# A change to a kernel

A Trainium2 kernel in raw Bass. Each change is traced through the code before it is run; then its result is given, and at the end why.

## The inputs

From the reference program:

~~~python
D_MODEL = 2048
BATCH = 1
SEQ = 256
DEPTH = 1
CHUNK = 64
Q_BLOCK = 128
N_MIXERS = 3
RMS_EPS = 1e-6
SB_HEADS = 16
SB_HEAD_DIM = D_MODEL // SB_HEADS
HG_HEADS = 16
HG_KEY_DIM = D_MODEL // HG_HEADS
HG_VAL_DIM = D_MODEL // HG_HEADS
HG_WIDTH = HG_HEADS * HG_KEY_DIM
MLA_HEADS = 16
MLA_NOPE = 128
MLA_ROPE = 64
MLA_V = 128
MLA_Q_RANK = 768
MLA_KV_RANK = 512
ROPE_THETA = 10000.0
D_FF = 4 * D_MODEL
MIX_WIDTH = D_MODEL
POOL_WIDTH = MIX_WIDTH // 2
POOL_WINDOWS = (2, 4, 8, 16)
POOL_GROUPS = len(POOL_WINDOWS)
POOL_GROUP_DIM = POOL_WIDTH // POOL_GROUPS
NSA_HEADS = 16
NSA_HEAD_DIM = (MIX_WIDTH - POOL_WIDTH) // NSA_HEADS
NSA_KV_GROUPS = 4
NSA_Q_PER_KV = NSA_HEADS // NSA_KV_GROUPS
KV_WIDTH = NSA_KV_GROUPS * NSA_HEAD_DIM
N_BRANCH = 3
CMP_BLOCK = 32
CMP_STRIDE = 16
CMP_HIDDEN = 256
SEL_BLOCK = 64
N_SEL = 8
WINDOW = 512
FORCE_SCORE = 1e4
IN_SPLITS = (POOL_WIDTH, NSA_HEADS * NSA_HEAD_DIM) + (KV_WIDTH,) * 6 + (NSA_HEADS * N_BRANCH,)
REL_BUCKETS = 32
def setup_inputs(seed=0):
    out = dict(first_inputs(seed))
    for name, value in second_inputs(seed + 1).items():
        if name != "x":
            out[name + "_2"] = value
    return out
def setup_inputs(seed=0):
    import zlib
    import numpy as np
    out = dict(_drawn_inputs(seed))
    spreads = {}
    factors = {'mix_norm_w_2': 2.977,
     'q_norm_w_2': 8.0,
     'k_norm_w_2': 8.0,
     'cmp_k_pos_2': 5.661,
     'cmp_k_b1_2': 35.467,
     'cmp_v_b1_2': 64.0,
     'pool_scale_2': 8.637,
     'ffn_norm_w_2': 16.879,
     'ple_norm_w_2': 64.0,
     'rel_bias_2': 2.975,
     'cmp_v_pos_2': 8.0}
    for name, (base, spread) in spreads.items():
        noise = np.random.default_rng([zlib.crc32(name.encode()), seed]).standard_normal(out[name].shape)
        drawn = base * np.exp(spread * noise) if base else spread * noise
        out[name] = __import__('jax').numpy.asarray(drawn.astype(out[name].dtype))
    for name, factor in factors.items():
        out[name] = (out[name] * factor).astype(out[name].dtype)
    return out
~~~

## The kernel

This version passes the check below. Parts that the changes do not touch are left out, as marked.

~~~python
from contextlib import ExitStack
import numpy as np
import concourse.bass as bass
from concourse import mybir
P = 128
F32 = mybir.dt.float32
U32 = mybir.dt.uint32
ALU = mybir.AluOpType
ACT = mybir.ActivationFunctionType
AX_X = mybir.AxisListType.X
S = 256
D = 2048
MT = S // P
KC = D // P
# ... lines 15 to 20 left out
TRI_W = 384
# ... lines 22 to 27 left out
WIN_REST = 48
WIN_BLOCKS = (2, 3, 4, 5, 6, 7, 0, 1)
PH, NK, TOPK = 8, 128, 16
SLOTS = PH * TOPK
# ... lines 32 to 49 left out
def win_width(n):
    return WIN_REST if WIN_BLOCKS[n] == 7 else 512
# ... lines 52 to 61 left out
def host_constants():
    k, q = np.arange(P)[:, None], np.arange(P)[None, :]
    ident = (k == q).astype(np.float32)
    tri = (k >= q).astype(np.float32)
    ones = np.ones((P, P), np.float32)
# ... lines 67 to 69 left out
    iota = np.broadcast_to(np.arange(TOPK, dtype=np.float32), (P, TOPK))
    cst = np.concatenate([ident, tri, ones, flip, neg, iota], axis=1)
# ... lines 72 to 79 left out
    for y in range(511):
        rel = 255 - y
        if rel < 0:
            onehot[32, y] = 1.0
        elif rel < 16:
            onehot[rel, y] = 1.0
        else:
            large = 16 + int(np.float32(np.log(np.float32(rel) / np.float32(16))) / np.float32(np.log(128 / 16)) * np.float32(16))
            onehot[min(large, 31), y] = 1.0
    onehot[32, 511] = 1.0
    return {"cst": np.ascontiguousarray(cst), "band": np.ascontiguousarray(band), "onehot": onehot}
def build(nc, a, out, line_dram):
    with ExitStack() as ctx:
        def sem(name):
            return ctx.enter_context(nc.semaphore(name))
        placed = [(nc.sbuf_base + 63) // 64 * 64]
        def place(name, cols, dt=F32, offset=None):
            at_ = placed[0] if offset is None else offset
            if offset is None:
                placed[0] += (4 * cols + 31) // 32 * 32
            t = nc.alloc_sbuf_tensor_at(name, [P, cols], dt, offset=at_)
            return t, at_
        F32R = mybir.dt.float32r
        raw, raw_at = place("raw", 4 * 2048)
        wh, wh_at = place("wh", 4 * 1024, F32R)
        wl, _ = place("wl", 4 * 1024, F32R)
        vrows, _ = place("vrows", 16384, offset=raw_at)
        mrows, _ = place("mrows", 8192, offset=wh_at)
        Ah, ah_at = place("Ah", KC * S, F32R)
        Al, al_at = place("Al", KC * S, F32R)
        eacc, _ = place("eacc", MT * D, offset=ah_at)
        best, _ = place("best", KC * S, offset=al_at)
        big, big_at = place("big", 16384)
        hTh, _ = place("hTh", 32 * S, F32R, offset=big_at)
        hTl, _ = place("hTl", 32 * S, F32R, offset=big_at + 4 * 32 * S)
        x_res, _ = place("x_res", MT * D)
# ... lines 116 to 122 stand in the diff
        ms = place("ms", MT)[0]
        rt = place("rt", MT)[0]
        rstd = place("rstd", MT)[0]
        ss_y = place("ss_y", MT * NT)[0]
        rsq1 = place("rsq1", MT)[0]
        rfin = place("rfin", MT)[0]
        rmix = place("rmix", MT)[0]
        relb = place("relb", 16)[0]
        qnw = place("qnw", DK)[0]
        knw = place("knw", DK)[0]
        psc, b1c, posT = gT[:, 80:88], gT[:, 88:92], gT[:, 92:124]
        gates = place("gates", MT * WIN_REST)[0]
        opened_gates = place("opened_gates", MT * WIN_REST)[0]
        nrm = place("nrm", 3 * 64)[0]
        idx = gbc[:, 0:MT * SLOTS].bitcast(U32)
        gts = gbc[:, MT * SLOTS:2 * MT * SLOTS]
        idxc = place("idxc", GROUPS * EG, U32)[0]
        hcur = place("hcur", GROUPS * EG)[0]
        hgel = place("hgel", GROUPS * EG)[0]
        wcur = place("wcur", GROUPS * EG)[0]
        banks = [ctx.enter_context(nc.psum_tensor(f"bank{b}", [P, 512], F32)) for b in range(8)]
        ident, tri, ones, flip = (cst[:, n * P:(n + 1) * P] for n in range(4))
        neg = cst[:, 4 * P:4 * P + TRI_W]
        iota16 = cst[:, 4 * P + TRI_W:]
        def v3(t, o, x, y):
            return t[:, o:o + x * y].rearrange("p (x y) -> p x y", x=x)
        raw_half = [v3(raw, h * 1024, 2, 512) for h in range(8)]
        whv = [v3(wh, s * 1024, 2, 512) for s in range(4)]
        whf = [v3(wh[:, :].bitcast(F32), s * 1024, 2, 512) for s in range(4)]
        wlv = [v3(wl, s * 1024, 2, 512) for s in range(4)]
        Ahf = v3(Ah[:, :].bitcast(F32), 0, KC, S)
        hThf = hTh[:, :].bitcast(F32)
        xr = v3(x_res, 0, MT, D)
        tm = v3(tmp, 0, MT, D)
        Ah_v, Al_v = v3(Ah, 0, KC, S), v3(Al, 0, KC, S)
# ... lines 158 to 163 stand in the diff
        U = v3(big, 0, MT, POOL_W)
        qn = big[:, 2048:4096].rearrange("p (m j r l d) -> p m j r l d", m=MT, j=2, r=R, l=2)
        qn3 = v3(big, 2048, MT * 16, DK)
        qTa = v3(big, 4096, 8, S)
        kvc = v3(big, 6144, MT, 512)
        kn = big[:, 7168:8192].rearrange("p (b m c) -> p b m c", b=2, m=MT)
        kn3 = v3(big, 7168, 16, DK)
        vn = big[:, 8192:9216].rearrange("p (b m c) -> p b m c", b=2, m=MT)
        kTn = big[:, 9216:10240].rearrange("p (b j s) -> p b j s", b=2, j=2)
        TB = v3(big, 10240, 16, TRI_W)
        cT = v3(big, 9216, G, S)
        gw = big[0:WIN_REST, 1536:1792]
        hc = big[:, 3072:3584].rearrange("p (v h c) -> p v h c", v=2, h=2)
        Vcm = v3(big, 3584, G, DK)
        kcB = v3(big, 3840, 2, 2 * CPAD)
        kc2 = v3(big, 3968, 2, DK)
        flat = tmp[:, :].rearrange("p (l g c) -> p l g c", l=CMP_L, g=G)
        mixT = v3(gbc, 0, 8, S)
        csc = big[:, 0:512].rearrange("p (l q r j c) -> p l q r j c", l=2, q=MT, r=R, j=2)
        csc3 = v3(big, 0, 32, CPAD)
        cex3 = v3(big, 512, 32, CPAD)
        Pc = big[:, 1024:2048].rearrange("p (q r g c) -> p q r g c", q=MT, r=R, g=G)
        Pc3 = v3(big, 1024, 8, P)
        sA = [v3(tmp, n * 512, 2, S) for n in range(4)]
        pA = [v3(tmp, 2048 + n * 512, 4, P) for n in range(2)] + [v3(big, 2048 + n * 512, 4, P) for n in range(2)]
        ob = v3(big, 6144, MT, POOL_W)
        ot = v3(big, 3072, 8, DK)
        PcT = v3(tmp, 3072, 8, P)
        sk, skT = v3(big, 0, 16, P), v3(big, 2048, 16, P)
        qp = [v3(big, n * 1024, 4, S) for n in range(2)]
        scm = [[v3(big, 4096 + m * 1024 + j * 512, 4, P) for j in range(2)] for m in range(MT)]
        scm2 = [v3(big, 6144 + m * 512, 4, P) for m in range(MT)]
        scr = [[v3(eacc, 3072 + j * 512, 4, P) for j in range(2)],
               [v3(eacc, 1024 + j * 512, 4, P) for j in range(2)],
               [v3(eacc, 2048 + j * 512, 4, P) for j in range(2)]]
        HH = PH // 2
        SH = HH * TOPK
        early = (v3(big, 8192, 4, P), v3(big, 8704, 2, 256), v3(big, 9216, 2, 256), v3(big, 9728, 2 * TOPK, TOPK))
        scr_b = v3(best, 3584, 4, P)
        blocks = ((0, 0, 2), (0, 2, 2), (0, 4, 4), (1, 0, 4), (1, 4, 4))
        late = (v3(best, 0, 4, P), v3(best, 512, HH, 256), v3(best, 1536, HH, 256), v3(best, 2560, SH, TOPK))
        topv = [v3(gbc, 512 + m * 512, 16, TOPK) for m in range(MT)]
        topi = [v3(gbc, 768 + m * 512, 16, TOPK).bitcast(U32) for m in range(MT)]
        topf = v3(gbc, 1536, 8, TOPK)
        bv = v3(gbc, 1664, HH, TOPK)
        bp = v3(gbc, 1728, HH, TOPK).bitcast(U32)
        pq = v3(gbc, 1792, HH, TOPK).bitcast(U32)
# ... lines 211 to 232 left out
        hi_done = sem("hi_done")
        split_done = sem("split_done")
        parts_used = sem("parts_used")
        a_hi = sem("a_hi")
        o_hi = sem("o_hi")
        rmix_ready = sem("rmix_ready")
        misc_landed = sem("misc_landed")
        w2_landed = sem("w2_landed")
        h_squared = sem("h_squared")
        h_hi = sem("h_hi")
        acc_evac = [sem("acc_evac0"), sem("acc_evac1")]
        aux_done = sem("aux_done")
        aux_evac = [sem(f"aux_evac{b}") for b in range(4)]
        cst_landed = sem("cst_landed")
        gain_landed = sem("gain_landed")
        x_landed = [sem(f"x_landed{n}") for n in range(NT)]
        diag_made = sem("diag_made")
        rbc_summed = sem("rbc_summed")
        rbc_ready = sem("rbc_ready")
        small_landed = sem("small_landed")
        gbc_landed = sem("gbc_landed")
        oh_landed = sem("oh_landed")
        line_stored = sem("line_stored")
        tb_landed = sem("tb_landed")
        sk_landed = sem("sk_landed")
        ple_landed = sem("ple_landed")
        sq_done = sem("sq_done")
        ms_ready = sem("ms_ready")
        rt_ready = sem("rt_ready")
        x2_ready = sem("x2_ready")
        mask_row = sem("mask_row")
        first_gain = sem("first_gain")
        gains_turned = sem("gains_turned")
        gains_taken = sem("gains_taken")
        w_done = sem("w_done")
        act_link = sem("act_link")
# ... lines 269 to 274 stand in the diff
        qk_norm = sem("qk_norm")
        pads_ready = sem("pads_ready")
        flat_ready = sem("flat_ready")
        head_ms = sem("head_ms")
        head_rt = sem("head_rt")
        kc_ready = sem("kc_ready")
        cmp_shift = sem("cmp_shift")
        cmp_exp = sem("cmp_exp")
        pc_ready = sem("pc_ready")
        lg_done = sem("lg_done")
        s_ready = sem("s_ready")
        e_ready = sem("e_ready")
        turned = sem("turned")
        p_ready = sem("p_ready")
        co_done = sem("co_done")
        co_taken = [sem("co_taken0"), sem("co_taken1")]
        pv_done = sem("pv_done")
        o_added = sem("o_added")
        o_split = sem("o_split")
        scm_moved = sem("scm_moved")
        best_shift = sem("best_shift")
        best_exp = sem("best_exp")
        idx_ready = sem("idx_ready")
        diag_ready = [sem(f"diag_ready{g}") for g in range(GROUPS)]
        idx_copied = sem("idx_copied")
        u_landed = [sem(f"u_landed{g}") for g in range(GROUPS)]
        v_landed = [sem(f"v_landed{g}") for g in range(GROUPS)]
        dots_done = [sem(f"dots_done{g}") for g in range(GROUPS)]
        gelu_done = [sem(f"gelu_done{g}") for g in range(GROUPS)]
        v_done = [sem(f"v_done{g}") for g in range(GROUPS)]
        peer_added = sem("peer_added")
        x0_turned = sem("x0_turned")
        x0_hi = sem("x0_hi")
        x0_lo = sem("x0_lo")
        x1_turned = sem("x1_turned")
        x1_hi = sem("x1_hi")
# ... lines 311 to 320 left out
        def aux(k):
            return banks[4 + k % 4]
# ... lines 323 to 331 left out
        def _(sp):
            def unit(j, q, dst, src, wait=True, d=0):
                if wait:
                    sp.wait_ge(split_done, 8 * j + 2 * q + 2 + d * 8)
                sp.dma_start(dst, src).then_inc(w_landed[q], 16)
# ... lines 337 to 341 left out
            for n in range(NT):
                cols = slice(n * 512, n * 512 + 512)
                sp.dma_start(xr[:, :, cols], a["x"].rearrange("(m p) d -> p m d", p=P)[:, :, cols]).then_inc(x_landed[n], 16)
# ... lines 345 to 355 left out
            for n in range(8):
                job(J_WIN + n, a["w_in"], WIN_BLOCKS[n] * 512, width=win_width(n))
                if n == 0:
                    for v, name in enumerate(("cmp_k_w2", "cmp_v_w2")):
                        sp.dma_start(v3(cst, P + v * P, 2, DK), a[name].rearrange("(h p) d -> p h d", p=P)
                                     ).then_inc(w2_landed, 16)
                    sp.wait_ge(x2_ready, 8)
                    sp.dma_start(gbc[0:33, 512:1024], a["onehot"]).then_inc(oh_landed, 16)
                if n == 2:
                    wait_aux_evac(sp, X["line"])
                    sp.dma_start(line_dram, gbc[0:16, 0:512]).then_inc(line_stored, 16)
                if n in (3, 4):
                    sp.wait_ge(line_stored, 16)
                    for f0 in range(8 * (n - 3), 8 * (n - 3) + 8, 4):
                        sp.dma_start(TB[:, f0:f0 + 4, :], bass.AP(line_dram.tensor, f0 * 512, [[1, P], [512, 4], [1, TRI_W]])
# ... lines 371 to 376 left out
            sp.wait_ge(parts_used, used(J_WIN + 7))
            sp.dma_start(v3(mrows, 0, 8, 256), a["pool_w"].rearrange("g (c p) d -> p (g c) d", p=P)
                         ).then_inc(misc_landed, 16)
            sp.dma_start(mrows[:, 2048:2048 + 4 * TRI_W], a["band"].rearrange("p g t -> p (g t)")
# ... lines 381 to 386 left out
            sp.wait_ge(parts_used, used(J_WOUT))
            sp.dma_start(sk, a["peer_sub_keys"].rearrange("h b k d -> k (h b) d")).then_inc(sk_landed, 16)
# ... lines 389 to 391 left out
            sp.wait_ge(dots_done[GROUPS - 1], EG * per)
            for c in range(2):
                sp.dma_start(plew[c], a["ple_w_proj"][c * P:(c + 1) * P, :].rearrange("p (k s) -> p k s", k=KC)
                             ).then_inc(ple_landed, 16)
            sp.dma_start(pin, a["p"].rearrange("(m p) d -> p m d", p=P)).then_inc(ple_landed, 16)
            rows = a["ple_w_gate"].rearrange("(c p) n -> p c n", p=P)
            sp.wait_ge(u_landed[GROUPS - 1], 16 * EG * MT * per)
            for q in range(4):
                if q % 2 == 0:
                    sp.wait_ge(v_done[q // 2], MT * per * EG + EG)
# ... lines 402 to 404 left out
            for n in range(NT):
                for m in range(MT):
                    parts = 2 if n == NT - 1 and m == MT - 1 else 1
                    for h in range(parts):
                        cols = slice(n * 512 + h * 256, n * 512 + h * 256 + 512 // parts)
                        sp.wait_ge(out_ready, 2 * n + m + 1 + h)
                        sp.dma_start(out[m * P:(m + 1) * P, cols], xf[m][:, cols]).then_inc(stored, 16)
            sp.wait_ge(stored, 16 * (NT * MT + 1))
        @block.scalar
        def _(act):
# ... lines 415 to 420 left out
            act.dma_start(cst[:, :], a["cst"]).then_inc(cst_landed, 16)
# ... lines 422 to 441 left out
            def conv(j, hq, d=0, width=512):
                act.wait_ge(w_landed[hq // 2], landed(j, hq // 2, d))
                act.wait_ge(parts_used, 8 * j + hq + 1 + d * 8)
                nc.scalar.copy(whv[hq % 4][:, :, 0:width], raw_half[hq][:, :, 0:width]).then_inc(hi_done, 1)
            def first(j, d=0, width=512):
                for hq in range(4):
                    conv(j, hq, d, width)
# ... lines 449 to 476 left out
            def weights_exp(g):
                wait_aux_evac(act, X["sb"] + 12 * g + 7)
                nc.scalar.activation(at, at, ACT.Exp).then_inc(at_ready, 1)
            def outputs_hi(g):
                for h in range(4):
                    k = X["sb"] + 12 * g + 8 + h
                    act.wait_ge(aux_done, k + 1)
                    nc.scalar.copy(O_[0][:, 4 * g + h, :], aux(k)[:, 0:S]).then_inc(o_hi, 1)
            def softplus_log(g):
                wait_aux_evac(act, X["sb"] + 12 * g + 3)
                nc.scalar.activation(ee, zm, ACT.Abs).then_inc(soft_ready, 1)
                act.wait_ge(soft_ready, 3 * g + 1)
                nc.scalar.activation(ee, ee, ACT.Exp, scale=-1.0).then_inc(soft_ready, 1)
                act.wait_ge(soft_ready, 3 * g + 2)
                nc.scalar.activation(ee, ee, ACT.Ln, bias=1.0).then_inc(soft_ready, 1)
            def values_evac(g):
                va = A_QKV + 3 * g + 2
                act.wait_ge(parts_used, used(J_QKV + 3 * g + 2))
                for m in range(MT):
                    nc.scalar.activation(V[:, m, :], banks[2 * (va % 2) + m][:, :], ACT.Copy, scale=rstd[:, m:m + 1]
                                         ).then_inc(acc_evac[va % 2], 1)
            for g in range(SB_GROUPS):
                jq = J_QKV + 3 * g
                if g:
                    values_evac(g - 1)
                    weights_exp(g - 1)
                for hq in range(4, 8):
                    if g == 0 and hq < 6:
                        for n in range(2 * hq - 8, 2 * hq - 6):
                            tile_squares(n, ss, spare[n])
                    conv(jq, hq)
                if g:
                    outputs_hi(g - 1)
                else:
                    root(0)
                first(jq + 1)
# ... lines 513 to 519 stand in the diff
                second(J_WO + n)
                if n == 0:
                    outputs_hi(3)
                else:
                    take_tile("norm1", 1, n - 1)
                first(J_WO + n + 1)
                wait_acc_evac(act, A_WO + n)
                tile_squares(n, ss, spare[n])
            act.sem_inc(h_ready, 2)
            for half, (j1, j2, a1, a2) in enumerate(((J_W1, J_W2, A_W1, A_W2), (J_W1B, J_W2B, A_W1B, A_W2B))):
                for n in range(8):
                    second(j1 + n, between=(lambda: take_tile("norm1", 1, 3)) if half + n == 0 else None, at=5)
                    first(j1 + n + 1)
                    act.wait_ge(parts_used, used(j1 + n))
                    act.wait_ge(h_ready, 8 * half + n + 1)
                    z = tmp[:, n % 2 * 1024:n % 2 * 1024 + 1024]
                    for b in range(2):
                        nc.scalar.activation(z[:, b * 512:b * 512 + 512], banks[2 * (n % 2) + b][:, :], ACT.Relu
                                             ).then_inc(acc_evac[n % 2], 1)
                    act.wait_ge(h_squared, 8 * half + n + 1)
                    nc.scalar.copy(hTh[:, n * 1024:n * 1024 + 1024], z).then_inc(h_hi, 1)
                for n in range(NT):
                    for kq in range(2):
                        second(j2 + 2 * n + kq)
                        if half and n and kq == 0:
                            take_tile("norm2", 2, n - 1)
                        first(j2 + 2 * n + kq + 1)
                    if half:
                        wait_acc_evac(act, a2 + n)
                        tile_squares(n, ss)
                        act.wait_ge(x2_ready, 2 * n + 2)
                        tile_squares(n, ss_y)
            def scaled_copy(dst, src, m):
                return nc.scalar.activation(dst, src, ACT.Copy, scale=rmix[:, m:m + 1])
            def take_queries(u0):
                for u in range(u0, u0 + 2):
                    k = X["qt"] + u
                    act.wait_ge(aux_done, k + 1)
                    nc.scalar.copy(qTa[:, 2 * u:2 * u + 2, :], aux(k)[:, :].rearrange("p (c s) -> p c s", c=2)
# ... lines 559 to 563 left out
            for n in range(8):
# ... lines 565 to 574 left out
                if n < 7:
                    for hq in range(4):
                        conv(J_WIN + n + 1, hq, width=win_width(n + 1))
                        if n == 6 and hq == 0:
                            k = X["gt"]
                            act.wait_ge(aux_done, k + 1)
                            for m in range(MT):
                                opened = nc.scalar.activation(opened_gates[:, m * WIN_REST:(m + 1) * WIN_REST],
                                                              aux(k)[:, m * WIN_REST:(m + 1) * WIN_REST],
# ... lines 584 to 592 left out
                if blk == 7:
                    nc.scalar.copy(gw, ps[0][0:WIN_REST, 0:S]).then_inc(acc_evac[n % 2], 2)
                else:
                    for m in range(MT):
                        if blk < 2:
                            scaled_copy(U[:, m, blk * 512:blk * 512 + 512], ps[m][:, :], m).then_inc(acc_evac[n % 2], 1)
                        elif blk < 4:
# ... lines 600 to 603 left out
                        elif blk == 4:
# ... lines 605 to 640 left out
            def take_turned(u):
# ... lines 642 to 645 left out
                nc.scalar.copy(pA[u % 4][:, 0:n, :], banks[4 + turn_use(u) % 2][:, 0:n * P].rearrange(
                    "p (n s) -> p n s", n=n)).then_inc(p_ready, 1)
            def out_hi(g):
                act.wait_ge(turned, out_turn_use(g) + 1)
                nc.scalar.copy(Ah_v[:, 8 + 2 * g:10 + 2 * g, :], banks[4 + out_turn_use(g) % 2][:, :].rearrange(
# ... lines 651 to 654 left out
            for n in range(2):
                nc.scalar.copy(ob[:, 0, n * 512:n * 512 + 512], banks[n][:, :]).then_inc(co_taken[0], 1)
# ... lines 657 to 682 left out
            def take_scores(j, homes):
                for m in range(MT):
                    k = X["psc"] + 2 * j + m
                    act.wait_ge(aux_done, k + 1)
                    nc.scalar.copy(homes[m], aux(k)[:, :].rearrange("p (h k) -> p h k", h=4)).then_inc(aux_evac[k % 4], 1)
            for j in range(4):
# ... lines 689 to 698 left out
                if j < 3:
                    first(J_WQ + j + 1)
# ... lines 701 to 703 left out
                for b in range(2):
                    nc.scalar.copy(qp[j % 2][:, 2 * b:2 * b + 2, :], banks[2 * (j % 2) + b][:, :].rearrange(
                        "p (f s) -> p f s", f=2)).then_inc(acc_evac[j % 2], 1)
            nc.scalar.copy(scr_b, scm[0][1]).then_inc(scm_moved, 1)
            nc.scalar.copy(eacc[:, 3072:4096], big[:, 5120:6144]).then_inc(scm_moved, 1)
            for m in range(MT):
                nc.scalar.copy(scr[1 + m][0], scm2[m]).then_inc(scm_moved, 1)
# ... lines 711 to 729 left out
            def take_projected(m):
                for n in range(NT):
                    act.wait_ge(pp_done, 4 + 4 * m if m else n + 1)
                    nc.scalar.copy(pp[m][:, n * 512:n * 512 + 512], banks[(n + 1) % 4][:, :]).then_inc(pp_taken, 1)
# ... lines 734 to 743 left out
            for i in range(5):
# ... lines 745 to 748 left out
                elif i == 1:
                    for n in range(NT):
                        gate_hi(0, n, banks[n], x0_turned, x0_hi)
                elif i == 2:
# ... lines 753 to 758 left out
            first(J_GATE)
            for n in range(NT):
                gate_hi(1, n, banks[4 + n], x1_turned, x1_hi)
            for n in range(NT):
# ... lines 763 to 766 left out
                if n < 3:
                    first(J_GATE + n + 1)
# ... lines 769 to 786 left out
        def _(dve):
# ... lines 788 to 799 left out
            def conv(j, hq, d=0, width=512):
                split_jobs = j - (j > J_CMP)
                dve.wait_ge(hi_done, 8 * split_jobs + hq + 1 + d * 8)
                V_.tensor_tensor(wlv[hq % 4][:, :, 0:width], raw_half[hq][:, :, 0:width], whf[hq % 4][:, :, 0:width],
                                 ALU.subtract).then_inc(split_done, 1)
            def first(j, d=0, width=512):
                for hq in range(4):
                    conv(j, hq, d, width)
# ... lines 808 to 812 left out
            def take_tile(name, gain, h0, n):
                for c in range(4 * n, 4 * n + 4):
# ... lines 815 to 817 left out
                    lo = V_.scalar_tensor_tensor(Al_v[:, c, :], aux(k)[:, (c % 2) * S:(c % 2 + 1) * S],
                                                 gT[:, 16 * gain + c:16 * gain + c + 1], Ahf[:, c, :],
                                                 ALU.mult, ALU.subtract)
# ... lines 821 to 862 left out
            def log_weights(g):
                for h in range(4):
                    k = X["sb"] + 12 * g + 4 + h
                    dve.wait_ge(aux_done, k + 1)
                    V_.tensor_tensor(at[:, h, :], zm[:, h, :], aux(k)[:, 0:TRI_W], ALU.subtract
                                     ).then_inc(aux_evac[k % 4], 1)
            def take_outputs(g):
                for h in range(4):
                    k = X["sb"] + 12 * g + 8 + h
                    dve.wait_ge(o_hi, 4 * g + h + 1)
                    at_ = slice((4 * g + h) * S, (4 * g + h + 1) * S)
                    hi = slice(1024 + (4 * g + h) * S, 1024 + (4 * g + h + 1) * S)
                    V_.tensor_tensor(tmp_r[:, at_], aux(k)[:, 0:S], hTlf[:, hi], ALU.subtract).then_inc(aux_evac[k % 4], 1)
            def masked_logits(g):
                for h in range(4):
                    k = X["sb"] + 12 * g + h
                    dve.wait_ge(aux_done, k + 1)
                    V_.tensor_tensor(zm[:, h, :], aux(k)[:, 0:TRI_W], neg, ALU.add).then_inc(aux_evac[k % 4], 1)
            for g in range(SB_GROUPS):
                jq = J_QKV + 3 * g
                if g:
                    log_weights(g - 1)
                second(jq)
                if g:
                    take_outputs(g - 1)
                else:
                    row_factors()
                first(jq + 1)
                rows = rbc[:, :].unsqueeze(1).broadcast_to((P, 2, S))
                qa, ka = A_QKV + 3 * g, A_QKV + 3 * g + 1
                dve.wait_ge(parts_used, used(jq))
                for b in range(2):
                    V_.scalar_tensor_tensor(qT[:, 2 * b:2 * b + 2, :], banks[2 * (qa % 2) + b][:, :].rearrange(
                        "p (h s) -> p h s", h=2), SB_SCALE, rows, ALU.mult, ALU.mult).then_inc(acc_evac[qa % 2], 1)
                second(jq + 1)
                first(jq + 2)
                dve.wait_ge(parts_used, used(jq + 1))
                for b in range(2):
                    V_.tensor_tensor(kT[:, 2 * b:2 * b + 2, :], banks[2 * (ka % 2) + b][:, :].rearrange(
                        "p (h s) -> p h s", h=2), rows, ALU.mult).then_inc(acc_evac[ka % 2], 1)
# ... lines 903 to 909 stand in the diff
                if n == 0:
                    take_outputs(3)
                else:
                    take_tile("norm1", 1, H_NORM1, n - 1)
                first(J_WO + n + 1)
                add_tile(used(J_WO + n), A_WO + n, n)
            for half, (j1, j2, a1, a2) in enumerate(((J_W1, J_W2, A_W1, A_W2), (J_W1B, J_W2B, A_W1B, A_W2B))):
                for n in range(8):
                    second(j1 + n, between=(lambda: take_tile("norm1", 1, H_NORM1, 3)) if half + n == 0 else None, at=5)
                    first(j1 + n + 1)
                    wait_acc_evac(dve, a1 + n)
                    h = tmp[:, n % 2 * 1024:n % 2 * 1024 + 1024]
                    V_.tensor_tensor(h, h, h, ALU.mult).then_inc(h_squared, 1)
                    if half + n == 0:
                        dve.wait_ge(sq_done, 16)
                        link(V_.tensor_reduce(rsq1[:, :], v3(ss, 0, MT, NT), AX_X, ALU.add))
                        link(V_.tensor_scalar(rsq1[:, :], rsq1[:, :], 1.0 / D, EPS, ALU.mult, ALU.add))
                        link(V_.reciprocal(rsq1[:, :], rsq1[:, :]))
                    dve.wait_ge(h_hi, 8 * half + n + 1)
                    cols = slice(n * 1024, n * 1024 + 1024)
                    V_.tensor_tensor(hTl[:, cols], h, hThf[:, cols], ALU.subtract).then_inc(h_ready, 1)
                for n in range(NT):
                    for kq in range(2):
                        second(j2 + 2 * n + kq)
                        if half and n and kq == 0:
                            take_tile("norm2", 2, H_NORM2, n - 1)
                        first(j2 + 2 * n + kq + 1)
                    add_scaled_tile(used(j2 + 2 * n + 1), a2 + n, n, rsq1)
                    if half:
                        if n == 0:
                            dve.wait_ge(gbc_landed, 16)
                        dve.wait_ge(sq_done, 16 + 4 * n + 2)
                        cols = slice(n * 512, n * 512 + 512)
                        for m in range(MT):
                            V_.tensor_tensor(xr[:, m, cols], xr[:, m, cols], gbc[:, cols], ALU.mult).then_inc(x2_ready, 1)
            def final_and_mix_norms():
# ... lines 946 to 976 left out
            for n in range(8):
                for hq in range(4, 8):
# ... lines 979 to 1010 left out
                    if n == 7 and hq == 7:
                        k = X["gr"]
                        dve.wait_ge(aux_done, k + 1)
                        V_.tensor_copy(gates[:, :], aux(k)[:, 0:MT * WIN_REST]).then_inc(aux_evac[k % 4], 1)
# ... lines 1015 to 1035 left out
            def pool_lo(g):
# ... lines 1037 to 1039 left out
                for c in range(2 * g, 2 * g + 2):
                    lo = V_.scalar_tensor_tensor(Al_v[:, c, :], aux(k)[:, (c % 2) * S:(c % 2 + 1) * S], psc[:, c:c + 1],
                                                 Ahf[:, c, :], ALU.mult, ALU.subtract)
# ... lines 1043 to 1082 left out
            V_.tensor_tensor(csc3, csc3, nrm[:, 0:32].unsqueeze(2).broadcast_to((P, 32, CPAD)), ALU.subtract
# ... lines 1084 to 1092 left out
            gv = gates[:, :].rearrange("p (m j l r b) -> p m j l r b", m=MT, j=2, l=2, r=R)
# ... lines 1094 to 1127 left out
            def group_out(gq):
# ... lines 1129 to 1132 left out
                g0 = q * WIN_REST + 12 * g
                gate = gates[:, g0:g0 + 12].rearrange("p (r t) -> p t r", t=3)[:, 1:3, :]
# ... lines 1135 to 1145 left out
            def out_lo(g):
                dve.wait_ge(a_hi, H_MIX + 8 + 2 * g + 2)
                V_.tensor_tensor(Al_v[:, 8 + 2 * g:10 + 2 * g, :], banks[4 + out_turn_use(g) % 2][:, :].rearrange(
                    "p (c s) -> p c s", c=2), Ahf[:, 8 + 2 * g:10 + 2 * g, :], ALU.subtract).then_inc(o_split, 1)
# ... lines 1150 to 1194 left out
            def pair_sums(block, cand):
# ... lines 1196 to 1199 left out
                for h in range(nh):
                    last = V_.tensor_tensor(cand[:, h, :].rearrange("p (i j) -> p i j", i=TOPK),
                                            t4[:, h, 0, :].unsqueeze(2).broadcast_to((P, TOPK, TOPK)),
                                            t4[:, h, 1, :].unsqueeze(1).broadcast_to((P, TOPK, TOPK)), ALU.add)
# ... lines 1204 to 1222 left out
            def pair_keys(block, part, op, arg, res, oh):
                nh = blocks[block][2]
                ns = nh * TOPK
# ... lines 1226 to 1228 left out
                link(V_.tensor_tensor(oh[:, 0:ns], pf[:, 0:ns].unsqueeze(2).broadcast_to((P, ns, TOPK)),
                                      iota16.unsqueeze(1).broadcast_to((P, ns, TOPK)), ALU.is_equal))
                oh4 = oh[:, 0:ns, :].rearrange("p (h k) t -> p h k t", h=nh)
                for h in range(nh):
                    last = V_.tensor_tensor(oh4[:, h], oh4[:, h], f4[:, h, part, :].unsqueeze(1).broadcast_to(
                        (P, TOPK, TOPK)), ALU.mult)
                link(last)
                link(V_.tensor_reduce(res[:, 0:ns], oh[:, 0:ns], AX_X, ALU.add))
            def expert_numbers(block):
                m, h0, nh = blocks[block]
                ns = nh * TOPK
                at_ = m * SLOTS + h0 * TOPK
# ... lines 1241 to 1243 left out
                V_.tensor_tensor(bv[:, 0:nh], bv[:, 0:nh], bs[:, 0:nh].unsqueeze(2).broadcast_to((P, nh, TOPK)),
                                 ALU.subtract).then_inc(best_shift, 1)
            def expert_weights(block):
# ... lines 1247 to 1250 left out
                at_ = m * SLOTS + h0 * TOPK
                link(V_.tensor_tensor(gts[:, at_:at_ + nh * TOPK].rearrange("p (h k) -> p h k", h=nh), bv[:, 0:nh],
                                      bs[:, 2 * HH:2 * HH + nh].unsqueeze(2).broadcast_to((P, nh, TOPK)), ALU.mult))
# ... lines 1254 to 1287 left out
            def route(step):
# ... lines 1289 to 1295 left out
                elif piece == 0:
                    best_keys(m, 2 * h0, scores[0], work)
                elif piece == 1:
# ... lines 1299 to 1301 left out
                elif piece == 3:
                    first_pairs(block, cand, candw)
                elif piece == 4:
                    second_pairs(block, candw)
                elif piece == 5:
                    pair_keys(block, 0, ALU.logical_shift_right, 4, i1, oh)
                elif piece == 6:
                    pair_keys(block, 1, ALU.bitwise_and, 15, i2, oh)
                    expert_numbers(block)
                elif piece == 7:
# ... lines 1312 to 1331 left out
            def gate_lo(m, n, bank, hi_, lo_):
                dve.wait_ge(hi_, 4 * n + 4)
                for c in range(4):
                    kc = 4 * n + c
                    lo = V_.scalar_tensor_tensor(Al_v[:, kc, m * P:(m + 1) * P], bank[:, c * P:(c + 1) * P],
                                                 gT[:, 64 + kc:65 + kc], Ahf[:, kc, m * P:(m + 1) * P],
                                                 ALU.mult, ALU.subtract)
# ... lines 1339 to 1381 left out
            for i in range(5):
# ... lines 1383 to 1387 left out
                elif i == 1:
# ... lines 1389 to 1391 left out
                elif i == 2:
                    dve.wait_ge(p_turned, 1)
                    V_.tensor_copy(pT, banks[0][:, :].rearrange("p (n s) -> p n s", n=4)).then_inc(p_moved, 1)
                elif i == 3:
# ... lines 1396 to 1408 left out
            for n in range(NT):
# ... lines 1410 to 1413 left out
                if n < 3:
                    first(J_GATE + n + 1)
# ... lines 1416 to 1430 left out
        def _(pe):
            def acc_free(n, more):
                pe.wait_ge(acc_evac[n % 2], 2 * (n // 2) + 2 + more)
            def rows_job(j, n, x=None, width=512, first=True, last=True, k0=0, jd=0, am=0,
                         before=None):
                xh, xl = A_ if x is None else x
                if first:
                    acc_free(n, am)
                for hq in range(8):
# ... lines 1440 to 1443 left out
                    for c in range(2):
                        kc = k0 + 2 * hq + c
                        for m in range(MT):
                            o = banks[2 * (n % 2) + m][:, 0:width]
                            ms_ = slice(m * P, (m + 1) * P)
                            nc.tensor.matmul(o, xh[:, kc, ms_], whv[s][:, c, 0:width],
                                             start=first and hq == 0 and c == 0, stop=False)
# ... lines 1451 to 1472 left out
                                                  skip_group_check=True)
                    mm.then_inc(parts_used, 1)
            def turn(k, pairs, order=ident):
                for n, (col, src) in enumerate(pairs):
                    mm = nc.tensor.transpose(aux(k)[:, col:col + P], src, order)
                mm.then_inc(aux_done, 1)
            def turn_tile(name, n):
                for u in range(2 * n, 2 * n + 2):
                    k = X[name] + u
                    wait_aux_free(pe, k)
                    turn(k, [((2 * c + m) * P, xr[:, m, (2 * u + c) * P:(2 * u + c + 1) * P])
                             for c in range(2) for m in range(MT)])
            for pair in acc_evac:
                pe.sem_inc(pair, 2)
            pe.sem_inc(parts_used, 4)
            pe.wait_ge(cst_landed, 16)
            pe.wait_ge(first_gain, 16)
            nc.tensor.transpose(aux(0)[:, 0:16], tmp[0:16, P:2 * P], ident[0:16, 0:16]).then_inc(aux_done, 1)
            for n in range(NT):
                pe.wait_ge(x_landed[n], 16)
                turn_tile("norm0", n)
            pe.wait_ge(gain_landed, 16 * 10)
            nc.tensor.transpose(banks[2][:, 0:124], tmp[0:124, 0:P], ident[0:124, 0:124]).then_inc(gains_turned, 1)
            def row_factors():
                pe.wait_ge(diag_made, 2)
                nc.tensor.matmul(banks[4][:, 0:S], ones, big[:, 2048:2048 + S], start=True, stop=True).then_inc(rbc_summed, 1)
            def sb_scores(g):
                wait_acc_evac(pe, A_QKV + 3 * g)
                wait_acc_evac(pe, A_QKV + 3 * g + 1)
                if g == 0:
                    pe.wait_ge(rbc_ready, 1)
                for h in range(4):
                    k = X["sb"] + 12 * g + h
                    wait_aux_free(pe, k)
                    nc.tensor.matmul(aux(k)[:, 0:S], kT[:, h, 0:P], qT[:, h, :], start=True, stop=True)
# ... lines 1508 to 1518 stand in the diff
                wait_acc_evac(pe, A_QKV + 3 * g + 2)
                for h in range(4):
                    k = X["sb"] + 12 * g + 8 + h
                    nc.tensor.matmul(aux(k)[:, 0:S], V[:, 0, h * P:(h + 1) * P], at[:, h, 0:S], start=True, stop=False)
                    nc.tensor.matmul(aux(k)[:, P:S], V[:, 1, h * P:(h + 1) * P], at[:, h, S:TRI_W], start=False,
                                     stop=True).then_inc(aux_done, 1)
            for g in range(SB_GROUPS):
                n = 3 * g
                def in_q_job(hq):
                    if g == 0:
# ... lines 1529 to 1535 stand in the diff
                        sb_scores(g)
                cols_job(J_QKV + n, A_QKV + n, before=in_q_job)
                if g == 0:
# ... lines 1539 to 1550 stand in the diff
                    if n and hq == 4:
                        wait_acc_evac(pe, A_WO + n - 1)
                        turn_tile("norm1", n - 1)
                rows_job(J_WO + n, A_WO + n, x=O_, before=before)
            for half, (j1, j2, a1, a2) in enumerate(((J_W1, J_W2, A_W1, A_W2), (J_W1B, J_W2B, A_W1B, A_W2B))):
                for n in range(8):
                    def before(hq):
                        if half + n == 0:
                            if hq == 2:
                                wait_acc_evac(pe, A_WO + 3)
                                turn_tile("norm1", 3)
                            wait_aux_evac(pe, X["norm1"] + hq)
                    cols_job(j1 + n, a1 + n, before=before)
                for n in range(NT):
                    for kq in range(2):
                        def before(hq):
                            if n == 0:
                                pe.wait_ge(h_ready, 2 + 8 * half + (16 * kq + 2 * hq) // 4 + 1)
                            if half and n and kq == 0 and hq == 4:
                                pe.wait_ge(x2_ready, 2 * n)
                                turn_tile("norm2", n - 1)
                        rows_job(j2 + 2 * n + kq, a2 + n, x=H_, k0=16 * kq, first=kq == 0, last=kq == 1, before=before)
            def gate_job(j, n):
                acc_free(n, 0)
                o = banks[2 * (n % 2)][0:WIN_REST, 0:S]
                for hq in range(8):
                    s = hq % 4
                    pe.wait_ge(split_done, 8 * j + hq + 9)
                    for c in range(2):
                        kc = 2 * hq + c
                        nc.tensor.matmul(o, whv[s][:, c, 0:WIN_REST], Ah_v[:, kc, :], start=kc == 0, stop=False)
                        nc.tensor.matmul(o, whv[s][:, c, 0:WIN_REST], Al_v[:, kc, :], start=False, stop=False)
                        mm = nc.tensor.matmul(o, wlv[s][:, c, 0:WIN_REST], Ah_v[:, kc, :], start=False, stop=kc == KC - 1)
                    mm.then_inc(parts_used, 1)
            for n in range(8):
                def before(hq):
# ... lines 1587 to 1604 left out
                    if n == 6 and hq == 5:
# ... lines 1606 to 1608 left out
                        for m in range(MT):
                            mm = nc.tensor.transpose(aux(k)[:, m * WIN_REST:(m + 1) * WIN_REST], gw[:, m * P:(m + 1) * P],
                                                     ident[0:WIN_REST, 0:WIN_REST])
# ... lines 1612 to 1618 left out
                    if n == 7 and hq == 5:
# ... lines 1620 to 1622 left out
                        nc.tensor.matmul(aux(k)[:, 0:MT * WIN_REST], flip, opened_gates[:, :], start=True, stop=True
# ... lines 1624 to 1653 left out
            band = v3(mrows, 2048, 4, TRI_W)
            poolw = v3(mrows, 0, 8, 256)
            w2c = [v3(cst, P + v * P, 2, DK) for v in range(2)]
            def mixed(u):
                k = mixed_use(u)
                wait_aux_free(pe, k)
                for c in range(2):
# ... lines 1661 to 1663 left out
                    mm = nc.tensor.matmul(aux(k)[:, c * S + P:(c + 1) * S], U[:, 1, cb * P:(cb + 1) * P],
                                          band[:, u, S:TRI_W], start=False, stop=True)
# ... lines 1666 to 1764 left out
            def att_values(u):
# ... lines 1766 to 1769 left out
                elif r == 0:
# ... lines 1771 to 1828 left out
            for j in range(4):
                def before(hq):
# ... lines 1831 to 1840 left out
                    elif hq == 2:
# ... lines 1842 to 1890 left out
            for i in range(5):
# ... lines 1892 to 1895 left out
                elif i == 1:
                    turn_side()
                elif i == 2:
                    project(0)
                elif i == 3:
# ... lines 1901 to 1941 left out
        def _(pool):
# ... lines 1943 to 2047 left out
~~~

## The check

Each version is built for the chip and then run in the instruction-level simulator with its race detector on. The run must end, and the outputs must be finite and agree with the reference within bounds. A version can fail by a data race, a semaphore race, a deadlock, NaN or inf, wrong values, a read of memory that it has not written, or a refusal by the build. The simulator fills memory that was never written with NaN and refuses most reads of bytes that still belong to an earlier tile.

## Change 1, to the kernel above

~~~diff
--- before.py
+++ after.py
@@ -116,7 +116,9 @@
         tmp, tmp_at = place("tmp", MT * D)
         tmp_r, _ = place("tmp_r", MT * D, F32R, offset=tmp_at)
         gbc, _ = place("gbc", D)
-        cst, _ = place("cst", 4 * P + TRI_W + TOPK)
+        cst, cst_at = place("cst", 4 * P + TRI_W + TOPK)
+        sums_r, _ = place("sums_r", 2 * P, F32R, offset=cst_at + 4 * P)
+        sps, _ = place("sps", 2 * 4 * TRI_W, F32R, offset=big_at + 4 * 13312)
         gT = place("gT", 124)[0]
         rbc = place("rbc", S)[0]
         ss = place("ss", MT * NT)[0]
@@ -158,6 +160,9 @@
         A_ = (Ah_v, Al_v)
         H_ = (v3(hTh, 0, 32, S), v3(hTl, 0, 32, S))
         qT, kT, V = v3(big, 0, 4, S), v3(big, 1024, 4, S), v3(big, 2048, MT, 512)
+        tri_r, ones_r = sums_r[:, 0:P], sums_r[:, P:2 * P]
+        sph, spl = v3(sps, 0, 4, TRI_W), v3(sps, 4 * TRI_W, 4, TRI_W)
+        sphf = v3(sps[:, :].bitcast(F32), 0, 4, TRI_W)
         zm, ee, sp, at = (v3(big, 3072 + n * 1536, 4, TRI_W) for n in range(4))
         O_ = (v3(hTl, 1024, KC, S), v3(tmp_r, 0, KC, S))
         hTlf = hTl[:, :].bitcast(F32)
@@ -269,6 +274,8 @@
         dve_link = sem("dve_link")
         soft_ready = sem("soft_ready")
         sp_ready = sem("sp_ready")
+        sp_hi = sem("sp_hi")
+        sp_split = sem("sp_split")
         at_ready = sem("at_ready")
         h_ready = sem("h_ready")
         raw_ready = sem("raw_ready")
@@ -513,7 +520,11 @@
                 second(jq + 1)
                 first(jq + 2)
                 second(jq + 2, between=lambda: softplus_log(g), at=5)
-                first(jq + 3)
+                for hq in range(4):
+                    conv(jq + 3, hq)
+                    if hq == 1:
+                        act.wait_ge(sp_ready, g + 1)
+                        nc.scalar.copy(sph, sp).then_inc(sp_hi, 1)
             values_evac(3)
             weights_exp(3)
             for n in range(NT):
@@ -903,7 +914,11 @@
                 second(jq + 2, between=lambda: masked_logits(g), at=5)
                 dve.wait_ge(soft_ready, 3 * g + 3)
                 V_.scalar_tensor_tensor(sp, zm, 0.0, ee, ALU.max, ALU.add).then_inc(sp_ready, 1)
-                first(jq + 3)
+                for hq in range(4):
+                    conv(jq + 3, hq)
+                    if hq == 1:
+                        dve.wait_ge(sp_hi, g + 1)
+                        V_.tensor_tensor(spl, sp, sphf, ALU.subtract).then_inc(sp_split, 1)
             log_weights(3)
             for n in range(NT):
                 second(J_WO + n)
@@ -1508,11 +1523,13 @@
                     nc.tensor.matmul(aux(k)[:, S:TRI_W], kT[:, h, P:S], qT[:, h, P:S], start=True, stop=True
                                      ).then_inc(aux_done, 1)
             def sb_suffix(g):
-                pe.wait_ge(sp_ready, g + 1)
+                pe.wait_ge(sp_split, g + 1)
                 for h in range(4):
                     k = X["sb"] + 12 * g + 4 + h
-                    nc.tensor.matmul(aux(k)[:, 0:TRI_W], tri, sp[:, h, :], start=True, stop=False)
-                    nc.tensor.matmul(aux(k)[:, P:S], ones, sp[:, h, S:TRI_W], start=False, stop=True
+                    nc.tensor.matmul(aux(k)[:, 0:TRI_W], tri_r, sph[:, h, :], start=True, stop=False)
+                    nc.tensor.matmul(aux(k)[:, 0:TRI_W], tri_r, spl[:, h, :], start=False, stop=False)
+                    nc.tensor.matmul(aux(k)[:, P:S], ones_r, sph[:, h, S:TRI_W], start=False, stop=False)
+                    nc.tensor.matmul(aux(k)[:, P:S], ones_r, spl[:, h, S:TRI_W], start=False, stop=True
                                      ).then_inc(aux_done, 1)
             def sb_values(g):
                 pe.wait_ge(at_ready, g + 1)
@@ -1529,7 +1546,9 @@
                         wait_aux_evac(pe, X["norm0"] + hq)
                         if hq == 7:
                             row_factors()
-                    elif hq == 3:
+                    elif hq == 1:
+                        sb_suffix(g - 1)
+                    elif hq == 4:
                         sb_values(g - 1)
                 def in_v_job(hq):
                     if hq == 2:
@@ -1539,12 +1558,13 @@
                     pe.wait_ge(gains_taken, 1)
                 cols_job(J_QKV + n + 1, A_QKV + n + 1)
                 rows_job(J_QKV + n + 2, A_QKV + n + 2, before=in_v_job)
-                sb_suffix(g)
             for n in range(NT):
                 def before(hq):
                     if n == 0 and hq == 0:
                         wait_aux_evac(pe, X["sb"] + 35)
-                    if n == 0 and hq == 3:
+                    if n == 0 and hq == 1:
+                        sb_suffix(3)
+                    if n == 0 and hq == 4:
                         sb_values(3)
                     if n == 0 and hq == 6:
                         wait_aux_evac(pe, X["sb"] + 47)
~~~

### Trace

1. The hunks, in order.
- a. `cst` keeps its offset `cst_at`. New F32R aliases: `sums_r` (256 columns at byte `cst_at + 4 * P`) and `sps` (3072 columns at `big` column 13312).
- b. Views `tri_r`, `ones_r`, `sph`, `spl`, `sphf`.
- c. Semaphores `sp_hi`, `sp_split`.
- d. ACT: `first(jq + 3)` unrolled; after hq 1 it waits `sp_ready` and copies `sp` to `sph`.
- e. DVE: the same unroll; after hq 1 it waits `sp_hi` and writes `spl = sp - sphf`.
- f. PE `sb_suffix`: waits `sp_split`, four F32R matmuls per head into `aux(k)`.
- g. `in_q_job`: `sb_suffix(g - 1)` at hq 1, `sb_values` from hq 3 to hq 4.
- h. `sb_suffix(g)` after `rows_job` is removed; in the WO job `sb_suffix(3)` at hq 1, `sb_values(3)` at hq 4.

2. Addresses. Byte 512 is `cst` column 128, so `sums_r` covers columns 128..383, exactly `tri` and `ones`. `sps` covers `big` columns 13312..16383: 13312 + 3072 = 16384, in bounds. `at` ends at 3072 + 4·1536 = 9216. `O_[0]` is `hTl` 1024..5120, that is `big` 9216..13312. The fit is exact and both are aliases, so no space is added.

3. Does `sps` overlap a live tensor? `TB` (10240..16384) is loaded in the W_in phase. `hTl[:, cols]` reaches 13312 at FFN n = 5, behind `dve.wait_ge(h_hi, ...)`, which follows PE's W1 job, issued after `sb_suffix(3)`. That closes it.

4. ACT and DVE counts. DVE increments `sp_ready` to g + 1 before its conv loop; ACT waits g + 1, giving `sp_hi` = g + 1; DVE waits g + 1, giving `sp_split` = g + 1; PE waits g + 1. Values run 1, 2, 3, 4 with one incrementer each. `spl` reads `sp` and `sphf` after `sp_hi`, which follows `sp_ready`.

5. Reuse between groups. ACT rewrites `sph` at the end of group g + 1, after `values_evac(g)`, `weights_exp(g)` and its `wait_aux_evac(act, X["sb"] + 12 * g + 7)`. That wait follows `log_weights(g)`, which waits `aux_done` of suffix(g). DVE rewrites `spl` after its own `log_weights(g)` wait. DVE rewrites `sp` in group g + 1 after `soft_ready`, whose chain passes ACT's `weights_exp(g)` wait, itself raised by DVE instructions later than the `spl` write. All ordered.

6. Is there a cycle in the new schedule? Let j = jq + 3 and take `used(j)` as 8j + 12 (PE's initial 4 plus eight parts per job), `split_done` needed at part hq as 8j + hq + 1 + offset.
- ACT `conv(j, hq)` waits `parts_used >= 8j + hq + 1`, that is count 4 + 8(j − 1) + (hq + 5): PE part hq + 4 of job j − 1. Convs 0..3 need only job j − 1.
- ACT's copy comes after conv 1; it needs `sp_ready`, which DVE raises before its `conv(j, 0)`. DVE's `spl` comes after its conv 1, needing ACT's copy. No loop.
- PE in job j, before hq 1: suffix needs `sp_split`, available from the above.
- PE parts 1, 2, 3 need convs 1..3, issued before `values_evac` and `weights_exp` on ACT and before `log_weights` on DVE.
- DVE `log_weights(g − 1)` waits suffix's `aux_done` at hq 1: met. ACT `values_evac` needs `used(jq − 1)`: met. `weights_exp` then raises `at_ready`.
- PE before hq 4: `sb_values` waits `at_ready`: met. Part 4 needs `conv(jq, 4)`, which needs part 0 done. `outputs_hi` comes after convs 4..7, needing parts up to 3 and `sb_values`. All met.
- For g = 3 the WO job follows the same pattern: hq 1 suffix, hq 4 values, `second(J_WO)`, `outputs_hi(3)`, then hq 6 waits X + 47.
No deadlock.

7. WO job operands. `rows_job(J_WO, x=O_)` at part hq reads kc = 2hq, 2hq + 1; group 3 outputs (kc 12..15) are read from hq 6, behind the X + 47 wait, which is unchanged.

8. PSUM order. The aux numbering keeps its order on PE: scores X+12g..+3, suffix +4..+7, values +8..+11. Suffix has no `wait_aux_free`; its banks were read by `masked_logits(g)`, covered through `soft_ready`, `sp_ready`, `sp_hi`, `sp_split`: `softplus_log` waits `aux_evac` of X+12g+3, the last DVE read. `sb_values` overwrites banks read by `log_weights`, covered by `at_ready`. The open accumulation group of the job uses banks 0..3, the aux banks are 4..7. Within a head, the first matmul has `start=True` over 0:384 and the rest add onto set bits, as the Trainium skill's PSUM page describes accumulation.

9. Who writes `sums_r` before the first read? The diff adds no writer under that name. The bytes are written only by `act.dma_start(cst[:, :], a["cst"])`, as F32, under `cst`. `tri_r` is read at g = 0's suffix as a stationary F32R operand. Every other F32R operand here (`wh`, `wl`, `Ah`, `Al`, `hTh`, `hTl`, `tmp_r`, and new `sps`) is written by an engine instruction whose output is the F32R tensor, which is why separate placed F32R tensors exist and why `bitcast` goes only from F32R to F32. `sums_r` is the single exception. The values 0 and 1 are exact in any rounding, so the numbers would be right; the question is legality. The Trainium skill's DMA page treats a float32r destination as always a cast, so F32R is a distinct produced format, and the F32 DMA is not such a producer. Two outcomes follow: the build rejects an F32R matmul operand whose producer did not round to F32R, or the simulator sees bytes belonging to `cst` read under `sums_r`. Aliases such as `vrows`, `mrows`, `eacc` are each written under their own name before they are read. The skill does not state either check exactly.

10. Later uses of those bytes. `cmp_k_w2`/`cmp_v_w2` overwrite `cst` columns 128..383 in the W_in phase, long after suffix(3), behind SP's `split_done` waits of later jobs.

11. Weighing. Semaphores, banks and schedule trace clean. The one open fault is step 9: `tri_r`/`ones_r` are read as F32R with no F32R writer. Since the build for the chip comes before the simulator, a refusal of an unrounded F32R operand would be met first; a read of bytes owned by `cst` ranks second; a pass is possible if the alias is accepted, since a separate tensor name hides the producer from a name-based check. With no instruction writing `sums_r` at all, a per-tensor producer check has nothing to object to, while the simulator's tracking by tensor finds it unwritten. The forecast is a read of memory not written under that name.

Verdict before the run: it reads memory that it has not written, or goes out of bounds (chance of passing: 30 in 100).

### Result

The version read memory that it had not written, or went out of bounds.

~~~text
RuntimeError: Attempt to read data for sbuf tensor sums_r_66 (id: 23) accessed memory that's potentially conflicting with
  - cst_65 (line 100, 
~~~

## Why change 1 failed

Another version passed the same check. Against the failing version:

~~~diff
--- before.py
+++ after.py
@@ -116,8 +116,7 @@
         tmp, tmp_at = place("tmp", MT * D)
         tmp_r, _ = place("tmp_r", MT * D, F32R, offset=tmp_at)
         gbc, _ = place("gbc", D)
-        cst, cst_at = place("cst", 4 * P + TRI_W + TOPK)
-        sums_r, _ = place("sums_r", 2 * P, F32R, offset=cst_at + 4 * P)
+        cst, _ = place("cst", 4 * P + TRI_W + TOPK)
         sps, _ = place("sps", 2 * 4 * TRI_W, F32R, offset=big_at + 4 * 13312)
         gT = place("gT", 124)[0]
         rbc = place("rbc", S)[0]
@@ -133,7 +132,8 @@
         qnw = place("qnw", DK)[0]
         knw = place("knw", DK)[0]
         psc, b1c, posT = gT[:, 80:88], gT[:, 88:92], gT[:, 92:124]
-        gates = place("gates", MT * WIN_REST)[0]
+        gates, gates_at = place("gates", MT * WIN_REST)
+        sums_r, _ = place("sums_r", 2 * P, F32R, offset=gates_at)
         opened_gates = place("opened_gates", MT * WIN_REST)[0]
         nrm = place("nrm", 3 * 64)[0]
         idx = gbc[:, 0:MT * SLOTS].bitcast(U32)
@@ -912,6 +912,8 @@
                     V_.tensor_tensor(kT[:, 2 * b:2 * b + 2, :], banks[2 * (ka % 2) + b][:, :].rearrange(
                         "p (h s) -> p h s", h=2), rows, ALU.mult).then_inc(acc_evac[ka % 2], 1)
                 second(jq + 2, between=lambda: masked_logits(g), at=5)
+                if g == 0:
+                    V_.tensor_copy(sums_r[:, :], cst[:, P:3 * P])
                 dve.wait_ge(soft_ready, 3 * g + 3)
                 V_.scalar_tensor_tensor(sp, zm, 0.0, ee, ALU.max, ALU.add).then_inc(sp_ready, 1)
                 for hq in range(4):
~~~

`place("sums_r", 2 * P, F32R, offset=cst_at + 4 * P)` puts a second tensor at byte 512 of `cst`, columns 128..383, which hold `tri` and `ones`. The only printed writer of those bytes before the suffix is `act.dma_start(cst[:, :], a["cst"])`, under the name `cst`. No instruction writes `sums_r`. The first reader in code order is `matmul(aux(k)[:, 0:TRI_W], tri_r, sph[:, h, :], start=True, ...)` in `sb_suffix(0)`; the message names the two tensors, not the instruction. The deciding rule comes from the check's description and the message: most reads are refused while the bytes still belong to another tensor, and this matmul operand's read is one of them. The old suffix read `tri` and `ones` as slices of `cst`, under the name the DMA wrote.

The repair moves `sums_r` to `gates_at` and adds `V_.tensor_copy(sums_r[:, :], cst[:, P:3 * P])` on DVE at g == 0, ahead of the instructions that raise `sp_ready` and `sp_split`. That is a real writer with an F32R output, so the cause is removed rather than hidden. Its 256 columns run past the 96 of `gates` into the tensors placed after it; the simulator accepted that.

On a chip the bytes had landed behind `pe.wait_ge(cst_landed, 16)`. Whether float32-written bytes are read correctly as float32r is left open; not run.

The trace in hindsight. Step 9 found the cause: `sums_r` has no writer under its own name. The result settles its doubt: the build accepted the operand and the simulator refused the read. Step 11 ranked the build refusal first, then forecast the simulator by a guess about both checks. Its "the simulator's tracking by tensor finds it unwritten" is not what the message says: the message reports a conflict with `cst`, which is the second outcome of step 9.

Step 5 holds on a recount. Step 9's "`bitcast` goes only from F32R to F32" is too wide: `idx` is `gbc` bitcast to U32. Step 9's "Every other F32R operand... is written by an engine instruction" rests partly on left-out lines, as do `used(j)` = 8j + 12 in step 6 and the bodies of `wait_aux_evac` and `second` in steps 5, 6 and 8. The schedule stands unchanged in the passing version.

To carry over. When a change adds a tensor placed at another tensor's offset, find an instruction that writes those bytes under the new name, ordered before the first read; a load under the old name does not satisfy this check.
